# A change to a kernel

A Trainium2 kernel in raw Bass. Each change is traced through the code before it is run; then its result is given, and at the end why.

## The inputs

From the reference program:

~~~python
D_MODEL = 2048
BATCH = 1
SEQ = 256
DEPTH = 1
CHUNK = 64
D_MIX = D_MODEL
D_LRU = D_MIX // 2
N_LRU_HEADS = 8
LRU_HEAD_DIM = D_LRU // N_LRU_HEADS
D_SC = D_MIX - D_LRU
N_SC_GROUPS = 16
SC_GROUP_DIM = D_SC // N_SC_GROUPS
LRU_CONV_W = 4
SC_CONV_W = 3
RG_C = 8.0
D_FF = 5632
EPS = 1e-6
D_IN = 2 * D_LRU + 3 * D_SC
kernel_name = "hybrid_rglru_shortconv_macaron_block"
_drawn_inputs = setup_inputs
def setup_inputs(seed: int = 0) -> dict:
    key = jax.random.key(seed)
    ks = jax.random.split(key, 32)
    f32 = jnp.float32
    def nrm(k, shape, fan_in):
        return jax.random.normal(k, shape, f32) * (fan_in ** -0.5)
    def gain(k, shape):
        return 1.0 + 0.05 * jax.random.normal(k, shape, f32)
    L = DEPTH
    u = jax.random.uniform(ks[20], (L, D_LRU), f32, 0.9, 0.999)
    a0 = u ** (1.0 / RG_C)
    lam = jnp.log(a0) - jnp.log1p(-a0)
    return {
        "x": jax.random.normal(ks[0], (BATCH, SEQ, D_MODEL), f32),
        "ffn1_pre_g": gain(ks[1], (L, D_MODEL)),
        "ffn1_w_gate": nrm(ks[2], (L, D_MODEL, D_FF), D_MODEL),
        "ffn1_w_up": nrm(ks[3], (L, D_MODEL, D_FF), D_MODEL),
        "ffn1_w_down": nrm(ks[4], (L, D_FF, D_MODEL), D_FF),
        "ffn1_post_g": gain(ks[5], (L, D_MODEL)),
        "mix_pre_g": gain(ks[6], (L, D_MODEL)),
        "w_in": nrm(ks[7], (L, D_MODEL, D_IN), D_MODEL),
        "lru_conv_w": nrm(ks[8], (L, LRU_CONV_W, D_LRU), LRU_CONV_W),
        "lru_conv_b": 0.01 * jax.random.normal(ks[9], (L, D_LRU), f32),
        "lru_w_r": nrm(ks[10], (L, N_LRU_HEADS, LRU_HEAD_DIM, LRU_HEAD_DIM), LRU_HEAD_DIM),
        "lru_b_r": 0.01 * jax.random.normal(ks[11], (L, N_LRU_HEADS, LRU_HEAD_DIM), f32),
        "lru_w_i": nrm(ks[12], (L, N_LRU_HEADS, LRU_HEAD_DIM, LRU_HEAD_DIM), LRU_HEAD_DIM),
        "lru_b_i": 0.01 * jax.random.normal(ks[13], (L, N_LRU_HEADS, LRU_HEAD_DIM), f32),
        "lru_lambda": lam,
        "sc_conv_w": nrm(ks[14], (L, SC_CONV_W, D_SC), SC_CONV_W),
        "w_out": nrm(ks[15], (L, D_MIX, D_MODEL), D_MIX),
        "mix_post_g": gain(ks[16], (L, D_MODEL)),
        "ffn2_pre_g": gain(ks[17], (L, D_MODEL)),
        "ffn2_w_gate": nrm(ks[18], (L, D_MODEL, D_FF), D_MODEL),
        "ffn2_w_up": nrm(ks[19], (L, D_MODEL, D_FF), D_MODEL),
        "ffn2_w_down": nrm(ks[21], (L, D_FF, D_MODEL), D_FF),
        "ffn2_post_g": gain(ks[22], (L, D_MODEL)),
    }
def setup_inputs(seed=0):
    import zlib
    import numpy as np
    out = dict(_drawn_inputs(seed))
    spreads = {}
    factors = {'lru_conv_b': 3.309, 'lru_b_r': 64.0, 'lru_b_i': 52.549, 'ffn2_post_g': 3.577}
    for name, (base, spread) in spreads.items():
        noise = np.random.default_rng([zlib.crc32(name.encode()), seed]).standard_normal(out[name].shape)
        drawn = base * np.exp(spread * noise) if base else spread * noise
        out[name] = __import__('jax').numpy.asarray(drawn.astype(out[name].dtype))
    for name, factor in factors.items():
        out[name] = (out[name] * factor).astype(out[name].dtype)
    return out
~~~

## The kernel

This version passes the check below. Parts that the changes do not touch are left out, as marked.

~~~python
import concourse.bass as bass
from concourse import mybir
from contextlib import ExitStack
import math
P = 128
TOK = 2
W = 512
GK = 2
SLOTS = 4
EPS = 1e-6
def hybrid_block_kernel(nc, x, f1_pre, f1_wg, f1_wu, f1_wd, f1_post, mix_pre, w_in, conv_w, conv_b,
                        w_r, b_r, w_i, b_i, lam, sc_w, w_out, mix_post, f2_pre, f2_wg, f2_wu, f2_wd,
# ... lines 13 to 16 left out
    D, F = f1_wg.shape[1], f1_wg.shape[2]
# ... lines 18 to 21 left out
    T = TOK * P
    KD, KF = D // P, F // P
    MC = W // P
# ... lines 25 to 27 left out
    GP, GF = KD // GK, KF // GK
    assert x.shape == (1, T, D) and DIN == 5 * DL and 2 * DL == D and JC == 2 and HEADS == DL // P
    assert GP == 2 * SLOTS and GF == 22 and NC == 4
    four = [j % SLOTS for j in range(GP)]
# ... lines 32 to 37 left out
    before, uses, last_use, count = [], [], [None] * SLOTS, [0] * SLOTS
# ... lines 39 to 88 left out
    DU = GF - SLOTS
    NU = GF + DU
    KK = list(range(GF)) + [GF - 2, GF - 1]
    for k in range(SLOTS, GF - 2, 2):
        KK += [k + 1, k]
    DS = tuple(g for g, k in enumerate(KK) if k % 2 == 0 and (SLOTS + 2 if g < GF else SLOTS) <= k < GF - 2)
    ND, NF_D = len(DS), (GF - 2 - SLOTS) // 2
# ... lines 96 to 108 left out
    with ctx:
# ... lines 110 to 114 left out
        raw = sb("raw", [P, SLOTS, GK, W])
        w_hi = sb("w_hi", [P, SLOTS, GK, W], f32r)
        w_lo = sb("w_lo", [P, SLOTS, GK, W], f32r)
        xT_hi = sb("xT_hi", [P, KD, T], f32r)
        xT_lo = sb("xT_lo", [P, KD, T], f32r)
# ... lines 120 to 125 left out
        NB = 2 * KD + (TAPS_A + 4 + TAPS_B) * HEADS
        small_a = sb("small_a", [KD, P])
        small_b = sb("small_b", [NB, P])
        cst = sb("cst", [P, KD + NB])
# ... lines 130 to 154 left out
        x32, _ = at("x32", [P, KD, T], o)
# ... lines 156 to 161 left out
        ring = 4 * SLOTS * GK * W
        resid_at = ring_at + 3 * ring + 2 * 4 * KD * T
# ... lines 164 to 166 left out
        t_hi = [over("t_hi0", [P, 3, W], f32r, resid_at + 4 * TOK * D),
                over("t_hi1", [P, 3, W], f32r, region_at + 4 * KF * T + 4 * (KF - 2 * MC) * T)]
# ... lines 169 to 199 left out
        o = 4 * KD * T
        pad = TAPS_A - 1
        xc, o = at("xc", [P, MC, T], o)
        rr, o = at("rr", [P, MC, T], o)
        ii, o = at("ii", [P, MC, T], o)
        gl0, o = at("gl0", [P, MC, T], o)
        gl1, o = at("gl1", [P, MC, T], o)
        xpad, o = at("xpad", [P, MC, pad + T], o)
        assert o <= 4 * KF * T
        o = 4 * KF * T + 4 * KD * T
        aa, o = at("aa", [P, MC, T], o)
        bb, o = at("bb", [P, MC, T], o)
        cc, o = at("cc", [P, MC, T], o)
        yc, o = at("yc", [P, MC, T], o)
        yy, o = at("yy", [P, MC, T], o)
        w_ri, o = at("w_ri", [P, 2, HEADS, P], o)
        gl = (gl0, gl1)
        ps = ctx.enter_context(nc.psum_tensor("ps", [P, 8 * W], f32))
        XP, HD = 4, 6
        def bank(n, width=W, start=0):
            if isinstance(n, int):
                return ps[:, n * W + start:n * W + start + width]
            return ps[:, ds(n * W + start, width)]
        def columns(n, width=W):
            return slice(n * width, n * width + width) if isinstance(n, int) else ds(n * width, width)
        def part(t):
            return slice(t * P, t * P + P)
        raw_full = [sem(f"raw_full{s}") for s in range(SLOTS)]
# ... lines 228 to 248 left out
        blk_lo = sem("blk_lo")
# ... lines 250 to 345 left out
        def seven_sem(q, p):
            return seven_place(q, p) % 2
        def pair_count(f, q, p):
            units = [p in SEVEN[c] for c in range(HALVES)]
            return turns(q, 16 * sum(units[1:1 + TURN]), 16 * (sum(units) * f + sum(units[:q[1] + 1])))
        def raw_loads(c, p):
            return [32 if r in SEVEN[c] else 16 for r in range(p % 4, p + 1, 4)]
        def raw_count(f, q, p):
            halves = [sum(raw_loads(c, p % 4 + 4)) for c in range(HALVES)]
            return turns(q, sum(halves[1:1 + TURN]),
                         sum(halves) * f + sum(halves[:q[1]]) + sum(raw_loads(q[1], p)))
        def two_back(f, q, p):
            n = seven_place(q, p) - 2
            c = max(c for c in range(HALVES) if first_seven[c] <= n)
            return unit_count(f, (q[0], c), SEVEN[c][n - first_seven[c]])
        BLOCKS = [(0, 0), (0, 1), (1, 0), (1, 1), (0, 2), (0, 3), (1, 2), (1, 3)]
        NBLK = len(BLOCKS)
        CONV_W, CONV_B, B_R, B_I, LAM, SC_W = (
            3 * KD + HEADS * n for n in (0, TAPS_A, TAPS_A + 1, TAPS_A + 2, TAPS_A + 3, TAPS_A + 4))
        HI_FIRST = ("split:0 hi:0 split:1 hi:1 split:2 split:3 hi:2 hi:3 split:4 hi:4 split:5 hi:5 "
                    "split:6 split:7 hi:6 hi:7")
        LO_FIRST = HI_FIRST.replace("hi", "lo")
        HI = ("square:0 split:0 hi:0 split:1 split:2 square:1 hi:1 split:3 hi:2 hi:3 split:4 hi:4 "
              "split:5 hi:5 split:6 split:7 hi:6 hi:7")
        LO = ("part:0 part:1 post:0 update:0 update:1 split:0 lo:0 split:1 post:1 split:2 update:2 lo:1 update:3 "
              "lo:2 update:4 lo:3 bank:0 update:5 split:4 lo:4 bank:1 update:6 lo:5 split:6 "
              "update:7 split:7 lo:6 lo:7")
        POOL_SPLITS = ((), (3, 5), (3, 5))
        def order(steps):
            return [(what, int(n)) for what, n in (step.split(":") for step in steps.split())]
        PHASE = ("up1", "in", "up2")
        Z = [(kind, jc) for kinds in (("gate", "lru"), ("c", "x", "b")) for jc in range(JC) for kind in kinds]
        Z_COL = {kind: n * DL for n, kind in enumerate(("lru", "gate", "b", "c", "x"))}
        NZ = len(Z)
        Z_SCALE = {(q + 1, 3 if q else 5): q for q in range(NZ)}
        Z_TAKE = {(q + 2, 0): q for q in range(NZ - 1)}
        del Z_TAKE[8, 0]
        Z_TAKE[8, 3] = 6
        Z_TAKE[NZ, 5] = NZ - 1
        Y_PART = {(6, 6): 0, (8, 0): 1, (8, 5): 2, (NZ, 5): 3}
        block = ctx.enter_context(nc.Block())
        @block.sync
        def _(sync):
            def load(pl, j, src):
                s = pl.slot(j)
                if not pl.first(j):
                    sync.wait_ge(lo_ready, pl.freed(j))
                sync.dma_start(raw[:, s], src).then_inc(raw_full[s], 16)
            def load_gain(g, first=0, end=D):
                sync.dma_start(gpost[:, first:end], g[:, first:end].broadcast_to([P, end - first])).then_inc(gpost_in, 16)
            def load_small_b():
                row = 0
                for a, n in ((mix_pre[0].rearrange("(k p) -> k p", p=P), KD), (f2_pre[0].rearrange("(k p) -> k p", p=P), KD)):
# ... lines 399 to 406 left out
            def load_chunk(pl, w, c, js):
                for j in js:
                    load(pl, j, w[:, GK * j:GK * j + GK, columns(c)])
            def ffn(f):
# ... lines 411 to 419 left out
                for j in range(GP):
                    load_chunk(Place(up + GP), w_up, 0, [j])
                    if f == 1 and j == 3:
                        sync.wait_ge(resid_new, 2 * NBLK)
# ... lines 424 to 429 left out
                for g in range(NU):
# ... lines 431 to 437 left out
                    k, b = GK * KK[g], d_raw[d_place(g)]
# ... lines 439 to 444 left out
                    else:
                        sync.dma_start(b.rearrange("p (k n) c -> p k (n c)", k=GK),
                                       w_down[:, k:k + GK, first:first + 2 * W]).then_inc(d_full[g % 4], 16)
                pl = Place(down)
                for j in range(2 * SLOTS):
                    if j < SLOTS:
                        if j % 2 == 0:
                            sync.wait_ge(d_used, d_count(f, NU - 4 + j // 2))
                        sync.dma_start(raw[:, pl.slot(j)], w_down[:, GK * j:GK * j + GK, columns(2)]
                                       ).then_inc(raw_full[pl.slot(j)], 16)
                    else:
                        load(pl, j, w_down[:, GK * (j - SLOTS):GK * (j - SLOTS) + GK, columns(3)])
                    if j == SLOTS - 1:
# ... lines 458 to 461 left out
            def load_half(f, w, q):
                it, c = q
                for p in range(GP):
                    if c == 0 and p < 4:
# ... lines 466 to 468 left out
                        elif p == 0:
                            sync.wait_ge(blk_sq, NBLK * (2 * f + 1))
# ... lines 471 to 477 left out
                    if seven(q, p):
# ... lines 479 to 483 left out
                        sync.dma_start(raw_u[:, B12], w[:, GK * p + 1, cols(1, 1)]).then_inc(pair_raw[p], 16)
                    if q[1] or p >= 4:
                        sync.wait_ge(unit_used, unit_count(f, q, p - 4))
                    if seven(q, p):
                        sync.dma_start(raw_u[:, B21:B22 + 1].rearrange("p n c -> p (n c)"),
                                       w[:, GK * p, cols(0, 2)]).then_inc(unit_raw[p % 4], 16)
                        sync.dma_start(raw_u[:, B11], w[:, GK * p + 1, cols(0, 1)]).then_inc(unit_raw[p % 4], 16)
                    else:
                        sync.dma_start(raw_u.rearrange("p (k n) c -> p k (n c)", k=GK),
                                       w[:, GK * p:GK * p + GK, cols(0, 2)]).then_inc(unit_raw[p % 4], 16)
# ... lines 494 to 510 left out
            for n in range(TOK * NC):
                t, c = n // NC, n % NC
                sync.wait_ge(resid_new, 2 * NBLK + n + 1)
                sync.dma_start(out_v[:, t, columns(c)], resid[:, t, columns(c)]).then_inc(stored, 16)
            sync.wait_ge(stored, 16 * TOK * NC)
        @block.gpsimd
        def _(pool):
            pool.memset(power[:], -0.5).then_inc(pool_set, 1)
            pool.memset(sums[:, 0, :, NC - 1:NC], D * EPS).then_inc(eps_set, 1)
            pool.memset(ident[:], 0.0).then_inc(pool_set, 1)
            pool.wait_ge(pool_set, 2)
            pool.affine_select(out=ident[:], in_=ident[:], compare_op=ALU.not_equal, fill=1.0, base=0,
                               pattern=[[-1, P]], channel_multiplier=1).then_inc(pool_set, 1)
            def splits(r):
                pl = Place(starts[PHASE[r]])
                for j in POOL_SPLITS[r]:
                    pool.wait_ge(hi_ready, pl.count(j))
                    pool.wait_ge(lo_ready, pl.count(j - 1))
                    s = pl.slot(j)
                    pool.tensor_tensor(w_lo[:, s], raw[:, s], w_hi[:, s].bitcast(f32), ALU.subtract
                                       ).then_inc(lo_ready, 1)
            def pre(r):
                pool.wait_ge(mean_pre, r + 1)
                pool.tensor_tensor(rstd[:, 1, :], mean[:, 1, :], power[:], ALU.pow).then_inc(rstd_pre, 1)
            def forms(f):
                for k, (t, c) in enumerate(BLOCKS):
                    pool.wait_ge(blk_lo, NBLK * 2 * f + k + 1)
                    tiles = slice(MC * c, MC * c + MC)
                    pool.tensor_tensor(x32[:, tiles, part(t)], xT_hi[:, tiles, part(t)].bitcast(f32),
                                       xT_lo[:, tiles, part(t)].bitcast(f32), ALU.add).then_inc(x32_done, 1)
                pool.wait_ge(x32_done, NBLK * (f + 1))
                def form(name, p):
                    return xf32[:, FORM[p, name]:FORM_END:6, 1]
                def tile(p, k, t):
                    return x32[:, 2 * p + k:KD:4, part(t)]
                base = NF * f
                pool.tensor_tensor(form("D1", 0), tile(0, 1, 0), tile(0, 1, 1), ALU.subtract).then_inc(form_sum, 1)
                pool.tensor_tensor(xf32[:, FORM[0, "D2"], 1], x32[:, 0, part(0)], x32[:, 0, part(1)], ALU.subtract
                                   ).then_inc(form_sum, 1)
                pool.tensor_tensor(form("D1", 1), tile(1, 1, 0), tile(1, 1, 1), ALU.subtract).then_inc(form_sum, 1)
                pre(2 * f)
                pool.tensor_tensor(form("D2", 1), tile(1, 0, 0), tile(1, 0, 1), ALU.subtract).then_inc(form_sum, 1)
                pool.tensor_tensor(form("S1", 0), tile(0, 1, 1), tile(0, 0, 1), ALU.add).then_inc(form_sum, 1)
                pool.wait_ge(form_sum, base + 5)
                pool.tensor_tensor(form("S2", 0), form("S1", 0), tile(0, 1, 0), ALU.subtract).then_inc(form_sum, 1)
                pair_sum(f, 0, 2)
            def pair_sum(f, q, p):
                first = W + 2 * W * (q // 2)
                pool.wait_ge(pair_raw[p], pair_count(f, (0, q), p))
                pool.dma_start(unit(u_raw, p)[:, B12], ffn_w[f][q % 2][:, GK * p + 1, first:first + W],
# ... lines 561 to 568 left out
            def second_lo(f, q):
                b, lo, hi = unit(u_raw, 1), unit(u_lo, 1), unit(u_hi, 1)
                pool.wait_ge(unit_hi, unit_count(f, (0, q), 1))
                pool.wait_ge(t_lo_done, seven_count(f, (0, q), 0))
                pool.tensor_tensor(lo[:, 0:2], b[:, 0:2], hi[:, 0:2].bitcast(f32), ALU.subtract)
                pool.tensor_tensor(lo[:, 2:4], b[:, 2:4], hi[:, 2:4].bitcast(f32), ALU.subtract).then_inc(pool_lo, 1)
            def down_pairs(f):
                for g in DS:
# ... lines 577 to 580 left out
                    pool.dma_start(d_raw[d_place(g)][:, B12], ffn_w[f][2][:, GK * KK[g] + 1, first:first + W],
# ... lines 582 to 594 left out
        def _(act):
# ... lines 596 to 600 left out
            def split(pl, j):
# ... lines 602 to 628 left out
            def block_hi(r, k):
                t, c = BLOCKS[k]
                act.wait_ge(blk_xp, NBLK * r + k + 1)
                for m in range(MC):
                    f = MC * c + m
                    ins = sc.activation(xT_hi[:, f, part(t)], bank(2 * c + t, P, m * P), ACT.Copy,
                                        scale=cst[:, r * KD + f:r * KD + f + 1])
                ins.then_inc(blk_hi, 1)
            def block_squares(r, j):
                for k in (2 * j, 2 * j + 1):
                    t, c = BLOCKS[k]
                    if r:
                        act.wait_ge(resid_new, NBLK * (r - 1) + k + 1)
                    if k or r:
                        act.wait_ge(blk_sq, NBLK * r + k)
                    sc.activation(act_g[:, t], resid[:, t, columns(c)], ACT.Square,
                                  accum_out=sums[:, 1, t, c:c + 1]).then_inc(blk_sq, 1)
            def hand_over(r):
                pl = Place(starts[PHASE[r]])
                act.wait_ge(cst_ready, min(r, 1) + 1)
                for what, n in order(HI_FIRST if r == 0 else HI):
                    if what == "split":
                        split(pl, n)
                    elif what == "hi":
# ... lines 653 to 655 left out
            def hidden_copy(f, r, src, first, t):
                act.wait_ge(hid_xp, r)
                tiles = slice(first, first + MC) if isinstance(first, int) else ds(first, MC)
                sc.copy(hT32[:, tiles, part(t)], bank(src).rearrange("p (m q) -> p m q", q=P)).then_inc(hT_out, 1)
            def pair_copy(f, q, n, src=XB):
# ... lines 661 to 664 left out
                first = MC * (1 + 2 * i + k)
                if not isinstance(it, int):
                    r, first = it * (TURN * TOK) + r, it * (TURN * MC) + first
# ... lines 668 to 673 left out
            def first_chunks(f):
                pl = Place(starts[f"up{f + 1}"])
                for j in range(GP, 2 * GP):
# ... lines 677 to 681 left out
                    split(pl, j)
# ... lines 683 to 754 left out
            def hidden_hi(f, b):
                r = ROUNDS * f + (TOK if b == 0 else TOK + 2 * TOK * ((b + 1) // 2))
                act.wait_ge(hT_out, r)
                tiles = slice(MC * b, MC * b + MC)
                sc.copy(hT_hi[:, tiles], hT32[:, tiles]).then_inc(hT_hi_done, 1)
            def summed_chunks(g0, n_groups, hook):
                with act.Fori(0, NC - 1) as it:
                    pl = Place(g0 + n_groups, it, n_groups)
                    for j in range(n_groups):
# ... lines 764 to 767 left out
                        split(pl, j)
            def ffn(f):
# ... lines 770 to 818 left out
                for j in range(SLOTS):
                    split(last, j)
                first_sum_out(f, 1)
                for j in range(SLOTS, 2 * SLOTS):
                    split(last, j)
# ... lines 824 to 877 left out
            def gates(jc, what, ms):
                for m in ms:
                    hd = jc * MC + m
                    if what == "sigmoid":
# ... lines 882 to 884 left out
                        sc.activation(rr[:, m], bank(HD + m % 2, T), ACT.Sigmoid, bias=cst[:, B_R + hd:B_R + hd + 1])
                        sc.activation(ii[:, m], bank(HD + m % 2, T, T), ACT.Sigmoid,
                                      bias=cst[:, B_I + hd:B_I + hd + 1]).then_inc(head_sig, 1)
# ... lines 888 to 893 left out
                if what == "root":
                    act.wait_ge(tanh_done, MC * (jc + 1))
# ... lines 896 to 905 left out
            def mixer_steps(q, j):
# ... lines 907 to 914 left out
                if (q, j) in Y_PART:
                    n = Y_PART[q, j]
                    act.wait_ge(y_ready, n + 1)
                    sc.copy(hT_hi[:, MC * n:MC * n + MC, :], yy[:]).then_inc(y_hi, 1)
            ffn(0)
            hand_over(1)
            for q in range(1, NZ):
                for j in range(GP):
                    mixer_steps(q, j)
                    split(Place(starts["in"] + GP * q), j)
            for j in range(GP):
                mixer_steps(NZ, j)
                split(Place(starts["out"]), j)
# ... lines 928 to 932 left out
        def _(dve):
            ve = nc.vector
            steps = [0]
            def chain(ins):
                steps[0] += 1
                ins.then_inc(step, 1)
                dve.wait_ge(step, steps[0])
            def split(pl, j):
                s = pl.slot(j)
                dve.wait_ge(hi_ready, pl.count(j))
                ve.tensor_tensor(w_lo[:, s], raw[:, s], w_hi[:, s].bitcast(f32), ALU.subtract
                                 ).then_inc(lo_ready, 1)
            def gain_bank(d, n, t):
# ... lines 946 to 948 left out
                ve.scalar_tensor_tensor(out=out, in0=bank(n * 2 + t), scalar=math.sqrt(D if d == 1 else D / 4),
                                        in1=gpost[:, columns(n)], op0=ALU.mult, op1=ALU.mult).then_inc(fg_done, 1)
            def part_sum(d, t):
                dve.wait_ge(sq_done, TOK * NC * d + TOK * (NC - 2) + t + 1)
                dve.wait_ge(eps_set, 1)
                ve.reduce_sum(tot[:, 0, t:t + 1], sums[:, 0, t, 0:NC], axis=AX.X).then_inc(tot_post, 1)
            def post_norm(d, t):
                dve.wait_ge(root_post, TOK * d + t + 1)
                ve.reciprocal(rstd[:, 0, t:t + 1], root[:, t:t + 1]).then_inc(rstd_post, 1)
            def update(d, n, t, c):
                dve.wait_ge(rstd_post, TOK * d + t + 1)
                if d != 1:
                    dve.wait_ge(resid_back, 32 * (d // 2 + 1))
                    if c < 2:
                        dve.wait_ge(kept_out, 2 * TOK * (d // 2) + TOK * c + t + 1)
                dve.wait_ge(fg_done, TOK * NC * d + TOK * c + t + 1)
                ve.scalar_tensor_tensor(out=resid[:, t, columns(c)], in0=bank(2 * c + t),
                                        scalar=rstd[:, 0, t:t + 1], in1=resid[:, t, columns(c)],
                                        op0=ALU.mult, op1=ALU.add).then_inc(resid_new, 1)
            def block_lo(r, k):
                t, c = BLOCKS[k]
                dve.wait_ge(blk_hi, NBLK * r + k + 1)
                for m in range(MC):
                    f = MC * c + m
                    ins = ve.scalar_tensor_tensor(out=xT_lo[:, f, part(t)], in0=bank(2 * c + t, P, m * P),
                                                  scalar=cst[:, r * KD + f:r * KD + f + 1],
                                                  in1=xT_hi[:, f, part(t)].bitcast(f32),
                                                  op0=ALU.mult, op1=ALU.subtract)
                ins.then_inc(blk_lo, 1)
            def hand_over(r):
                pl = Place(starts[PHASE[r]])
                for what, n in order((LO_FIRST, LO, LO)[r]):
                    if what == "split":
                        if n - 1 in POOL_SPLITS[r]:
                            dve.wait_ge(lo_ready, pl.count(n - 1))
                        split(pl, n)
                    elif what == "lo":
                        block_lo(r, n)
                    elif what == "post":
                        post_norm(r - 1, n)
                    elif what == "part":
                        part_sum(r - 1, n)
                    elif what == "bank":
                        gain_bank(r - 1, NC - 1, n)
                    else:
                        update(r - 1, n, *BLOCKS[n])
            def pre_norm(r):
                dve.wait_ge(blk_sq, NBLK * (r + 1))
                ve.reduce_sum(tot[:, 1, :], sums[:, 1, :, 0:NC], axis=AX.X).then_inc(tot_pre, 1)
                dve.wait_ge(tot_pre, r + 1)
                ve.tensor_scalar(mean[:, 1, :], tot[:, 1, :], 1 / D, EPS, ALU.mult, ALU.add).then_inc(mean_pre, 1)
            def hidden(f):
                dve.wait_ge(w_used, starts[f"up{f + 1}"] + 2 * GP)
                dve.wait_ge(silu_done, TOK * (f + 1))
                for t in range(TOK):
                    ve.scalar_tensor_tensor(out=hid[:, t], in0=bank(2 + t), scalar=rstd[:, 1, t:t + 1],
                                            in1=act_g[:, t], op0=ALU.mult, op1=ALU.mult).then_inc(hid_done, 1)
            def pair_hidden(f, q, t):
                dve.wait_ge(act_ready, lin(q, 1, TOK * PAIRS * f + t))
                dve.wait_ge(evac, lin(q, EVAC, EVAC * (HALVES * f + 1)))
                ve.scalar_tensor_tensor(out=half(q)[t][:], in0=half(q)[t][:], scalar=rstd[:, 1, t:t + 1],
                                        in1=half((0, 0))[t][:], op0=ALU.mult, op1=ALU.mult).then_inc(pair_hid, 1)
            def hidden_lo(f, b):
# ... lines 1012 to 1014 left out
                tiles = slice(MC * b, MC * b + MC)
                ve.tensor_tensor(hT_lo[:, tiles], hT32[:, tiles], hT_hi[:, tiles].bitcast(f32), ALU.subtract
                                 ).then_inc(hT_lo_done, 1)
            def fourth_sum(f):
                dve.wait_ge(form_sum, NF * f + 6)
                ve.tensor_tensor(xf32[:, FORM[0, "S4"]:FORM_END:6, 1], x32[:, 0:KD:4, part(0)],
                                 xf32[:, FORM[0, "S2"]:FORM_END:6, 1], ALU.subtract).then_inc(form_sum, 1)
            def sums_of_unit_3(f):
# ... lines 1023 to 1025 left out
                ve.tensor_tensor(one("S1"), x32[:, 7, part(1)], x32[:, 6, part(1)], ALU.add).then_inc(form_sum, 1)
                dve.wait_ge(form_sum, NF * f + 8)
                ve.tensor_tensor(one("S2"), one("S1"), x32[:, 7, part(0)], ALU.subtract).then_inc(form_sum, 1)
                dve.wait_ge(form_sum, NF * f + 9)
                ve.tensor_tensor(one("S4"), x32[:, 6, part(0)], one("S2"), ALU.subtract).then_inc(form_sum, 1)
            def form_lo_of(f, *ns):
                for n in ns:
# ... lines 1033 to 1035 left out
                    ve.tensor_tensor(xf[:, FORMS[n], 1], xf32[:, FORMS[n], 1], xf[:, FORMS[n], 0].bitcast(f32),
                                     ALU.subtract).then_inc(form_lo, 1)
            FORMS_AT = {GP + 5: (0, 1), GP + 6: (2,), GP + 7: (3,)}
            def first_chunks(f):
                pl = Place(starts[f"up{f + 1}"])
                for j in range(GP, 2 * GP):
# ... lines 1042 to 1045 left out
                    split(pl, j)
                    form_lo_of(f, *FORMS_AT.get(j, ()))
            def half_lo(f, q, p):
# ... lines 1049 to 1051 left out
                ve.tensor_tensor(unit(u_lo, p), unit(u_raw, p), unit(u_hi, p).bitcast(f32), ALU.subtract
                                 ).then_inc(unit_lo, 1)
            def half_sums(f, q, p):
# ... lines 1055 to 1062 left out
                ve.tensor_tensor(u[:, U2], b[:, B12], b[:, B22], ALU.subtract).then_inc(sums_done, 1)
                dve.wait_ge(sums_done, sums_count(f, q, p, 1))
                ve.tensor_tensor(u[:, V4:V3 + 1], b[:, B21:B11 + 1:2], u[:, U2:U2 + 1].broadcast_to([P, 2, W]),
                                 ALU.subtract).then_inc(sums_done, 1)
            def sums_lo(f, q, p):
                u = seven_sem(q, p)
                dve.wait_ge(t_hi_done, seven_count(f, q, p))
                ve.tensor_tensor(t_lo[:, u], tsum[:, u], t_hi[u][:].bitcast(f32), ALU.subtract).then_inc(t_lo_done, 1)
            def bank_sums(f, q, js):
                e = [product(q, b) for b in range(4)]
                base, banks = EVAC * HALVES * f, 5 * HALVES * f
                for j in js:
                    if j == 0:
                        dve.wait_ge(m1_out, lin(q, 1, HALVES * f + 1))
                        dve.wait_ge(bank_done, lin(q, 5, banks + 2))
                        ins = ve.tensor_tensor(e[1], bank(M6), e[0], ALU.add)
                    elif j == 1:
                        dve.wait_ge(evac, lin(q, EVAC, base + 1))
                        dve.wait_ge(unit_used, unit_count(f, q, LAST_SEVEN))
                        ins = ve.tensor_tensor(e[2], e[1], bank(M7), ALU.subtract)
                    elif j == 2:
                        dve.wait_ge(bank_done, lin(q, 5, banks + 4))
                        ins = ve.tensor_tensor(e[0], bank(M2), e[0], ALU.add)
                    elif j == 3:
                        dve.wait_ge(evac, lin(q, EVAC, base + 2))
                        ins = ve.tensor_tensor(e[1], bank(M3), e[1], ALU.subtract)
                    elif j == 4:
                        dve.wait_ge(bank_done, lin(q, 5, banks + 5))
                        ins = ve.tensor_tensor(e[3], bank(M5), e[2], ALU.subtract)
                    elif j == 5:
                        dve.wait_ge(evac, lin(q, EVAC, base + 4))
                        ins = ve.tensor_tensor(e[1], bank(M5), e[1], ALU.add)
                    else:
                        dve.wait_ge(evac, lin(q, EVAC, base + 5))
                        dve.wait_ge(unit_used, unit_count(f, q, GP - 1))
                        ins = ve.tensor_tensor(e[2], bank(M4), e[2], ALU.add)
                    ins.then_inc(evac, 1)
# ... lines 1100 to 1138 left out
            def summed_chunks(d, g0, n_groups, hook):
                with dve.Fori(0, NC - 1) as it:
                    for j in range(n_groups):
# ... lines 1142 to 1144 left out
                        split(Place(g0 + n_groups, it, n_groups), j)
            def ffn(f):
# ... lines 1147 to 1208 left out
                for j in range(SLOTS):
                    split(last, j)
# ... lines 1211 to 1213 left out
                for j in range(SLOTS, 2 * SLOTS):
                    split(last, j)
# ... lines 1216 to 1219 left out
            def down_form(f, n, late=False):
                units = D_FORMS[late]
                def tile(k, t):
                    first = GK * (SLOTS + 2 * units.start) + k
                    return hT32[:, first:first + 2 * GK * (units.stop - units.start - 1) + 1:2 * GK, part(t)]
# ... lines 1225 to 1233 left out
                if n == S1:
                    ins = ve.tensor_tensor(form(S1), tile(1, 1), tile(0, 1), ALU.add)
                elif n == S2:
                    ins = ve.tensor_tensor(form(S2), form(S1), tile(1, 0), ALU.subtract)
                elif n == S4:
                    ins = ve.tensor_tensor(form(S4), tile(0, 0), form(S2), ALU.subtract)
                else:
                    ins = ve.tensor_tensor(form(D1), tile(1, 0), tile(1, 1), ALU.subtract)
                ins.then_inc(d_form, 1)
            def down_form_lo(f, n, late=False):
                u = D_FORMS[late]
                dve.wait_ge(d_form_hi, 8 * f + 4 * late + n + 1)
                ve.tensor_tensor(xg[:, u, n, 1], xg32[:, u, n, 1], xg[:, u, n, 0].bitcast(f32), ALU.subtract
                                 ).then_inc(d_form_lo, 1)
            def down_lo(f, p):
# ... lines 1249 to 1252 left out
                ve.tensor_tensor(d_lo[n][:], d_raw[n][:], d_hi[n][:].bitcast(f32), ALU.subtract).then_inc(d_lo_done, 1)
            def down_sums(f, p):
# ... lines 1255 to 1266 left out
                ve.tensor_tensor(dsum[:, U2], b[:, B12], b[:, B22], ALU.subtract).then_inc(d_sums, 1)
                dve.wait_ge(d_sums, 2 * ds_count(f, p) - 1)
                ve.tensor_tensor(dsum[:, V4:V3 + 1], b[:, B21:B11 + 1:2], dsum[:, U2:U2 + 1].broadcast_to([P, 2, W]),
                                 ALU.subtract).then_inc(d_sums, 1)
            def down_sums_lo(f, p):
                dve.wait_ge(dsum_hi_done, ds_count(f, p))
                ve.tensor_tensor(dsum_lo[:], dsum[:], dsum_hi[:].bitcast(f32), ALU.subtract).then_inc(dsum_lo_done, 1)
            def down_rest(f, pair):
# ... lines 1275 to 1283 left out
                ve.tensor_tensor(n21, n12, total(N7), ALU.subtract).then_inc(rest_ready, 1)
                ve.tensor_tensor(n12, total(N5), n12, ALU.subtract).then_inc(rest_ready, 1)
                dve.wait_ge(rest_ready, done + 2)
                ve.tensor_tensor(n22, total(N5), n21, ALU.subtract).then_inc(rest_ready, 1)
            def add_rest(f, t, c):
# ... lines 1289 to 1295 left out
                elif c == 2:
                    dve.wait_ge(w_used, pl.count(SLOTS - 1))
# ... lines 1298 to 1301 left out
            def softplus(what):
                s, q, neg, w, w2 = (soft[:, n] for n in range(5))
                if what == "lambda":
                    dve.wait_ge(small_xp, 2)
                    ve.tensor_copy(cst[:, KD:], bank(7, NB)).then_inc(cst_ready, 1)
                    dve.wait_ge(cst_ready, 2)
                    lam_t = cst[:, LAM:LAM + HEADS]
                    chain(ve.tensor_scalar(neg, lam_t, -1.0, None, ALU.mult))
                    ve.tensor_tensor(s, lam_t, neg, ALU.min).then_inc(lam_neg, 1)
                elif what == "series":
                    dve.wait_ge(lam_sig, 1)
                    chain(ve.tensor_scalar(w, q, -1.0, 2.0, ALU.mult, ALU.add))
                    chain(ve.reciprocal(w, w))
                    chain(ve.tensor_tensor(w, w, q, ALU.mult))
                    chain(ve.tensor_tensor(w2, w, w, ALU.mult))
                    chain(ve.tensor_scalar(s, w2, 1 / 17, None, ALU.mult))
                    for k in range(7, 0, -1):
                        chain(ve.scalar_tensor_tensor(out=s, in0=s, scalar=1 / (2 * k + 1), in1=w2,
                                                      op0=ALU.add, op1=ALU.mult))
                else:
                    chain(ve.scalar_tensor_tensor(out=s, in0=s, scalar=1.0, in1=w, op0=ALU.add, op1=ALU.mult))
                    chain(ve.tensor_scalar(neg, neg, 0.0, 4.0, ALU.max, ALU.mult))
                    chain(ve.scalar_tensor_tensor(out=sp4[:], in0=s, scalar=8.0, in1=neg,
                                                  op0=ALU.mult, op1=ALU.add))
                    chain(ve.tensor_scalar(sp8n[:], sp4[:], -2.0, None, ALU.mult))
            def conv(dst, m, first_col, taps, weights, bias, done=None):
                for k in range(taps):
                    src = xpad[:, m, first_col + k:first_col + k + T]
                    wk = cst[:, weights + HEADS * k:weights + HEADS * k + 1]
                    if k == 0 and bias is not None:
                        ins = ve.tensor_scalar(dst[:, m], src, wk, bias, ALU.mult, ALU.add)
                    elif k == 0:
                        ins = ve.tensor_scalar(dst[:, m], src, wk, None, ALU.mult)
                    else:
                        ins = ve.scalar_tensor_tensor(out=dst[:, m], in0=src, scalar=wk, in1=dst[:, m],
                                                      op0=ALU.mult, op1=ALU.add)
                    if k == taps - 1 and done is not None:
                        ins.then_inc(done, 1)
                    else:
                        chain(ins)
            def lru_conv(jc, m):
                hd = jc * MC + m
                dve.wait_ge(z_taken, 2 * Z.index(("lru", jc)) + 2)
                if jc:
                    dve.wait_ge(head_mm, MC * jc)
                conv(xc, m, 0, TAPS_A, CONV_W + hd, cst[:, CONV_B + hd:CONV_B + hd + 1], xc_ready)
            def lru(jc, what):
                if what == "ix":
                    dve.wait_ge(head_sig, jc * MC + MC)
                    chain(ve.tensor_tensor(ii[:], ii[:], xc[:], ALU.mult))
                elif what == "b":
                    dve.wait_ge(sqrt_done, jc + 1)
                    chain(ve.scalar_tensor_tensor(out=bb[:], in0=aa[:], scalar=1.0, in1=bb[:],
                                                  op0=ALU.add, op1=ALU.mult))
                    chain(ve.tensor_tensor(bb[:], bb[:], ii[:], ALU.mult))
                elif what[0] == "s":
                    for m in (int(what[1]), int(what[1]) + 1):
                        chain(ve.tensor_tensor_scan(out=yc[:, m], data0=aa[:, m], data1=bb[:, m], initial=0.0,
                                                    op0=ALU.mult, op1=ALU.add))
                else:
                    if jc:
                        dve.wait_ge(y_lo, jc)
                    ve.tensor_tensor(yy[:], yc[:], gl[jc][:], ALU.mult).then_inc(y_ready, 1)
            def z_take(q):
# ... lines 1366 to 1373 left out
                for h in range(2):
                    src = bank(XP + h).rearrange("p (m q) -> p m q", q=T)
                    dst = slice(2 * h, 2 * h + 2)
                    if kind == "x":
                        ve.tensor_tensor(xpad[:, dst, pad:], src, cc[:, dst], ALU.mult).then_inc(z_taken, 1)
                    else:
                        ve.tensor_tensor(yy[:, dst], src, yc[:, dst], ALU.mult).then_inc(z_taken, 1)
# ... lines 1381 to 1383 left out
            def short_conv(jc, m):
                ft = jc * MC + m
# ... lines 1386 to 1388 left out
            LRU_CONV = {(Z.index(("lru", jc)) + 2, 1 + m): (jc, m) for jc in range(JC) for m in range(MC)}
# ... lines 1390 to 1395 left out
            def mixer_steps(q, j):
# ... lines 1397 to 1406 left out
                if (q, j) in Y_PART:
                    n = Y_PART[q, j]
                    dve.wait_ge(y_hi, n + 1)
                    ve.tensor_tensor(hT_lo[:, MC * n:MC * n + MC, :], yy[:],
                                     hT_hi[:, MC * n:MC * n + MC, :].bitcast(f32), ALU.subtract).then_inc(y_lo, 1)
            ve.memset(hT_lo[:, 0:GK, :].bitcast(f32), 0.0).then_inc(idle_set, 1)
            dve.wait_ge(small_xp, 1)
            ve.tensor_copy(cst[:, 0:KD], bank(6, KD)).then_inc(cst_ready, 1)
# ... lines 1415 to 1417 left out
            for q in range(1, NZ):
                for j in range(GP):
                    mixer_steps(q, j)
                    split(Place(starts["in"] + GP * q), j)
            for j in range(GP):
                mixer_steps(NZ, j)
                split(Place(starts["out"]), j)
# ... lines 1425 to 1428 left out
            for t in range(TOK):
                gain_bank(2, NC - 1, t)
                post_norm(2, t)
                for c in range(NC):
                    update(2, NC * t + c, t, c)
        @block.tensor
        def _(pe):
            te = nc.tensor
            def products(pl, j, hi, lo, kt, t, dst, start, stop, onto=False):
                s = pl.slot(j)
                for k in range(GK):
                    xh, xl = hi[:, kt + k, part(t)], lo[:, kt + k, part(t)]
                    te.matmul(dst, xh, w_hi[:, s, k], start=start and k == 0, stop=False, skip_group_check=onto)
                    te.matmul(dst, xh, w_lo[:, s, k], start=False, stop=False, skip_group_check=onto)
                    last = te.matmul(dst, xl, w_hi[:, s, k], start=False, stop=stop and k == GK - 1,
                                     skip_group_check=onto)
                return last
            def group(pl, j, hi, lo, jk, n_groups, banks):
                pe.wait_ge(lo_ready, pl.count(j))
                for t in range(TOK):
                    last = products(pl, j, hi, lo, GK * jk, t, banks[t], jk == 0, jk == n_groups - 1)
                last.then_inc(w_used, 1)
            def last_groups(pl, j0, hi, lo, n_groups, banks, at_group=None, r=None):
                for t in range(TOK):
                    for j in range(j0, n_groups):
                        if r and t == 1 and j == j0 + 2:
                            block_transpose(r, 0)
                        if t == 0:
                            if at_group:
                                at_group(j)
                            pe.wait_ge(lo_ready, pl.count(j))
                        last = products(pl, j, hi, lo, GK * j, t, banks[t], j == 0, j == n_groups - 1)
                        if t == TOK - 1:
                            last.then_inc(w_used, 1)
                    if t == 0:
                        last.then_inc(tok0_done, 1)
            def idle_products(n, tiles=GK):
                for _ in range(n):
                    te.matmul(bank(7, tiles * T), hT_lo[:, 0, part(0)],
                              hT_lo[:, 0:tiles, :].rearrange("p k n -> p (k n)"), start=True, stop=True)
            def block_transpose(r, k):
                t, c = BLOCKS[k]
                if r:
                    pe.wait_ge(resid_new, NBLK * (r - 1) + k + 1)
                else:
                    pe.wait_ge(x_in[k], 16)
                for m in range(MC):
                    last = te.transpose(bank(2 * c + t, P, m * P), resid[:, t, c * W + m * P:c * W + m * P + P],
                                        ident[:])
                last.then_inc(blk_xp, 1)
            def first_chunk(r):
                pl = Place(starts[PHASE[r]])
                def mm(k, h):
                    t, c = BLOCKS[k]
                    j = 2 * c + h
                    pe.wait_ge(lo_ready, pl.count(j))
                    pe.wait_ge(blk_lo, NBLK * r + k + 1)
                    last = products(pl, j, xT_hi, xT_lo, GK * j, t, bank(t), j == 0, j == GP - 1)
                    if t == TOK - 1:
                        last.then_inc(w_used, 1)
                if not r:
                    idle_products(6)
                    block_transpose(r, 0)
                block_transpose(r, 1)
                if not r:
                    idle_products(9, 1)
                mm(0, 0)
                mm(0, 1)
                block_transpose(r, 2)
                mm(1, 0)
                block_transpose(r, 3)
                mm(1, 1)
                for k in range(2, NBLK):
                    mm(k, 0)
                    if k + 2 < NBLK:
                        block_transpose(r, k + 2)
                    mm(k, 1)
            def summed_chunks(g0, n_groups, r):
                def chunk(pl, n, r=None):
                    banks = (bank(n * 2), bank(n * 2 + 1))
                    for j in range(n_groups - 4):
                        group(pl, j, hT_hi, hT_lo, j, n_groups, banks)
                    last_groups(pl, n_groups - 4, hT_hi, hT_lo, n_groups, banks, r=r)
                with pe.Fori(0, NC - 2) as it:
                    chunk(Place(g0 + n_groups, it, n_groups), it + 1)
                chunk(Place(g0 + (NC - 1) * n_groups), NC - 1, r)
            def hidden_transpose(f, t):
                pe.wait_ge(hid_done, TOK * (f + 1))
                if t:
                    pe.wait_ge(hT_out, ROUNDS * f + t)
                for m in range(MC):
                    last = te.transpose(bank(XB, P, m * P), hid[:, t, m * P:m * P + P], ident[:])
                last.then_inc(hid_xp, 1)
            def pair_transpose(f, q, n, dst):
# ... lines 1523 to 1526 left out
                for m in range(MC):
                    last = te.transpose(bank(dst, P, m * P), half((0, 1))[t][:, k, m * P:m * P + P], ident[:])
                last.then_inc(hid_xp, 1)
            def three(dst, xs, hi, lo, start, stop):
                te.matmul(dst, xs[0], hi, start=start, stop=False)
                te.matmul(dst, xs[0], lo, start=False, stop=False)
                return te.matmul(dst, xs[1], hi, start=False, stop=stop)
            def half_unit(f, q, p):
                c = q[1]
                a12, a22, a11, a21 = ((xT_hi[:, 2 * p + k, part(t)], xT_lo[:, 2 * p + k, part(t)])
# ... lines 1537 to 1614 left out
            def ffn(f):
# ... lines 1616 to 1620 left out
                for j in range(GP):
                    group(Place(up + GP), j, xT_hi, xT_lo, j, GP, (bank(2), bank(3)))
# ... lines 1623 to 1644 left out
            def down_unit(f, g):
                k0, first, last_of_pair = GK * KK[g], g in (0, GF), g == GF - 1
                a12, a22, a11, a21 = ((hT_hi[:, k0 + k, part(t)], hT_lo[:, k0 + k, part(t)])
                                      for k in range(GK) for t in range(TOK))
# ... lines 1649 to 1665 left out
                def form(n):
                    m = (KK[g] - SLOTS) // 2
# ... lines 1668 to 1678 left out
                if end and g > GF:
                    last.then_inc(n1_done, 1)
                three(d_bank(g, N2), a12, *b21, False, False)
                three(d_bank(g, N3), form(S4), *b22, False, g == NU - 1)
                three(d_bank(g, N5), form(S1), *b12, first, end)
                pe.wait_ge(dsum_lo_done, ds_count(f, g))
                last = three(d_bank(g, N6), form(S2), *sum_of(U2), first, end)
                if end:
                    last.then_inc(n6_done, 1)
                last = three(d_bank(g, N7), form(D1), *sum_of(V3), first, end)
                if end:
                    last.then_inc(n7_done, 1)
                three(d_bank(g, N4), a22, *sum_of(V4), False, False).then_inc(d_used, 1)
            def down_last(f, pl, r):
                for j in range(SLOTS):
                    pe.wait_ge(lo_ready, pl.count(j))
                    for t in range(TOK):
                        last = products(pl, j, hT_hi, hT_lo, GK * j, t, bank((N2, N4)[t]), False, j == SLOTS - 1)
                    last.then_inc(w_used, 1)
                for t in range(TOK):
                    pe.wait_ge(rest_added, TOK * NC * f + 2 * TOK + t + 1)
                    for j in range(SLOTS, 2 * SLOTS):
                        if r and t == 1 and j == SLOTS + 3:
                            block_transpose(r, 0)
                        if t == 0:
                            pe.wait_ge(lo_ready, pl.count(j))
                        last = products(pl, j, hT_hi, hT_lo, GK * (j - SLOTS), t, bank((N3, N8)[t]), False,
                                        j == 2 * SLOTS - 1, True)
                        if t == TOK - 1:
                            last.then_inc(w_used, 1)
                    if t == 0:
                        last.then_inc(tok0_done, 1)
            def z_transpose(q):
                pe.wait_ge(z_out, TOK * (q + 1))
                if q:
                    pe.wait_ge(z_taken, 2 * q)
                for t in range(TOK):
                    for m in range(MC):
                        last = te.transpose(bank(XP + m // 2, P, (m % 2) * T + t * P),
                                            hid[:, t, m * P:m * P + P], ident[:])
                last.then_inc(z_xp, 1)
            def head_products(jc, ms):
                for m in ms:
                    hd = jc * MC + m
                    pe.wait_ge(xc_ready, hd + 1)
                    pe.wait_ge(heads_in, 32)
# ... lines 1725 to 1736 left out
            te.transpose(bank(6, KD), small_a[:], ident[0:KD, 0:KD]).then_inc(small_xp, 1)
# ... lines 1738 to 1740 left out
            for q in range(1, NZ):
# ... lines 1742 to 1744 left out
                for j in range(GP):
                    group(pl, j, xT_hi, xT_lo, j, GP, (bank(2 * (q % 2)), bank(2 * (q % 2) + 1)))
# ... lines 1747 to 1784 left out
~~~

## The check

Each version is built for the chip and then run in the instruction-level simulator with its race detector on. The run must end, and the outputs must be finite and agree with the reference within bounds. A version can fail by a data race, a semaphore race, a deadlock, NaN or inf, wrong values, a read of memory that it has not written, or a refusal by the build. The simulator fills memory that was never written with NaN and refuses most reads of bytes that still belong to an earlier tile. The race detector takes semaphore waits and drains, with what follows from them, as order. Queue order serves between TensorE's matmuls and transposes, except in the row-tile case below; on another engine it does not order a compute instruction's write after an earlier compute instruction's read, whatever the distance. It also counts as data races, when nothing orders them, two engines on one PSUM bank and 32-partition quadrant, reads included; two matmuls from different row tiles of one tiling mode into one bank and quadrant; and two Pool instructions in which different Q7 cores both read or both write the same 16 partitions, the cores being counted from each operand's start partition. A wait on an engine's compute instruction covers its earlier compute instructions. Most reads of SBUF or PSUM bytes last written under another tensor's name are refused, padding included.

## Change 1, to the kernel above

~~~diff
--- before.py
+++ after.py
@@ -534,7 +534,7 @@
                 pool.tensor_tensor(rstd[:, 1, :], mean[:, 1, :], power[:], ALU.pow).then_inc(rstd_pre, 1)
             def forms(f):
                 for k, (t, c) in enumerate(BLOCKS):
-                    pool.wait_ge(blk_lo, NBLK * 2 * f + k + 1)
+                    pool.wait_ge(blk_lo, MC * (NBLK * 2 * f + k + 1))
                     tiles = slice(MC * c, MC * c + MC)
                     pool.tensor_tensor(x32[:, tiles, part(t)], xT_hi[:, tiles, part(t)].bitcast(f32),
                                        xT_lo[:, tiles, part(t)].bitcast(f32), ALU.add).then_inc(x32_done, 1)
@@ -970,11 +970,10 @@
                 dve.wait_ge(blk_hi, NBLK * r + k + 1)
                 for m in range(MC):
                     f = MC * c + m
-                    ins = ve.scalar_tensor_tensor(out=xT_lo[:, f, part(t)], in0=bank(2 * c + t, P, m * P),
-                                                  scalar=cst[:, r * KD + f:r * KD + f + 1],
-                                                  in1=xT_hi[:, f, part(t)].bitcast(f32),
-                                                  op0=ALU.mult, op1=ALU.subtract)
-                ins.then_inc(blk_lo, 1)
+                    ve.scalar_tensor_tensor(out=xT_lo[:, f, part(t)], in0=bank(2 * c + t, P, m * P),
+                                            scalar=cst[:, r * KD + f:r * KD + f + 1],
+                                            in1=xT_hi[:, f, part(t)].bitcast(f32),
+                                            op0=ALU.mult, op1=ALU.subtract).then_inc(blk_lo, 1)
             def hand_over(r):
                 pl = Place(starts[PHASE[r]])
                 for what, n in order((LO_FIRST, LO, LO)[r]):
@@ -1482,7 +1481,7 @@
                     t, c = BLOCKS[k]
                     j = 2 * c + h
                     pe.wait_ge(lo_ready, pl.count(j))
-                    pe.wait_ge(blk_lo, NBLK * r + k + 1)
+                    pe.wait_ge(blk_lo, MC * (NBLK * r + k) + GK * (h + 1))
                     last = products(pl, j, xT_hi, xT_lo, GK * j, t, bank(t), j == 0, j == GP - 1)
                     if t == TOK - 1:
                         last.then_inc(w_used, 1)
~~~

### Trace

1. The diff in order.
 - `forms`, on Pool: the `blk_lo` target becomes `MC * (NBLK * 2 * f + k + 1)`. It guards the reads of `xT_hi` and `xT_lo` that fill `x32`.
 - `block_lo`, on VectorE: each of the MC instructions now carries `.then_inc(blk_lo, 1)`, where only the last did. Operands are unchanged: out `xT_lo[:, f, part(t)]`, in0 `bank(2 * c + t, P, m * P)` in PSUM, in1 `xT_hi`.
 - `mm` in `first_chunk`, on TensorE: the target becomes `MC * (NBLK * r + k) + GK * (h + 1)`. It guards the matmuls that read `xT_lo` and write `bank(t)`.

2. Constants: P = 128 and W = 512, so MC = 4; GK = 2; `NBLK = len(BLOCKS)` = 8. One block now gives 4 increments and one round 32. After three rounds (r = 0, 1, 2) the total is 96. All the printed increments come from VectorE in program order, block 0 to 7, as `lo:0` to `lo:7` stand in LO_FIRST and in LO.

3. Pool hunk. Does the target still mean "block k of round 2f is complete"? For f = 0: k = 0 asks 4, k = 3 asks 16, k = 7 asks 32. For f = 1, round 2: k = 0 asks 4 * 17 = 68, which is the 64 of two rounds plus one block; k = 7 asks 96. Each is the count after the fourth instruction of block k, and `x32[:, tiles, part(t)]` reads just the four tiles of that block. The old count `16f + k + 1` scales by 4. This hunk is exact.

4. VectorE hunk. The four instructions of a block write four different tiles f = 4c + m and read four different 128-column parts of one bank. Nothing chains one to the next, so an increment on each changes no operand rule. The `dve.wait_ge(blk_hi, NBLK * r + k + 1)` still stands before all four, so ScalarE's reads of that bank and its `xT_hi` writes are over by then.

5. TensorE hunk, the operand side. `mm(k, h)` has j = 2c + h and `products` takes kt = GK * j = 4c + 2h, tiles 4c + 2h and 4c + 2h + 1. Those are m = 2h and 2h + 1 of the block.
 - mm(0, 0), r = 0: target 2, tiles 0 and 1. The second increment comes from m = 1, so both are written.
 - mm(0, 1): target 4, tiles 2 and 3. Met by m = 3.
 - mm(4, 0), block (0, 2): target 18, tiles 8 and 9. The 16 of four blocks plus two.
 - mm(7, 1), block (1, 3): target 32, tiles 14 and 15, the end of the round.
 - r = 2, mm(0, 0): target 66.
 So every `xT_lo` tile a matmul reads has been written. The operand reads close.

6. The same wait on the output side. What else did the old wait on the whole block protect? The matmuls write `bank(t)`, all 512 columns, since `bank` defaults to width W. The block's own source for `block_lo` is bank 2c + t. List them by k: block 0 (0, 0) source bank 0, destination bank 0; block 1 (0, 1) source 2, destination 0; block 2 (1, 0) source 1, destination 1; block 3 (1, 1) source 3, destination 1; block 4 (0, 2) source 4, destination 0; block 5 source 6, destination 0; block 6 (1, 2) source 5, destination 1; block 7 source 7, destination 1. Source and destination coincide for k = 0 and k = 2, where c = 0.

7. Block 0 by hand, r = 0. VectorE: `split:0`, then `lo:0` with m = 0 reading bank 0 columns 0 to 127 (blk_lo 1), m = 1 columns 128 to 255 (blk_lo 2), m = 2 columns 256 to 383 (3), m = 3 columns 384 to 511 (4). TensorE: `block_transpose(r, 1)` into bank 2, the idle products in bank 7, then mm(0, 0). Its second wait passes at blk_lo 2. Its first matmul then writes `bank(0)`, columns 0 to 511, with start true (`j == 0` and k == 0), while m = 2 and m = 3 may still be reading columns 256 to 511 of bank 0 on the same partitions.

8. Does another wait order m = 2 and m = 3 before that matmul? The first wait is `pe.wait_ge(lo_ready, pl.count(0))`. The body of `count` is left out, but the weight chunk in question is j = 0, whose split stands before `lo:0` in LO_FIRST; `split:1` stands after it, and only mm(0, 1) asks for j = 1. The wait inside `block_transpose(r, 1)` is on `x_in[1]`, a DMA. A wait on m = 1 covers what VectorE did earlier, never m = 2 or m = 3. No printed line orders them.

9. Is it a harmless overlap in different columns? No: the columns are the same bytes. Even disjoint columns would count, since the Trainium skill's PSUM page says a TensorE write and a VectorE access in one bank and 32-partition quadrant collide whatever the columns, and the hardware does not arbitrate. If the matmul lands first, m = 2 and m = 3 subtract from partial products instead of the transposed x, so `xT_lo` tiles 2 and 3 would also be wrong.

10. Block 2 repeats it: mm(2, 0) asks 10, and writes bank 1 with start true, while m = 2 and m = 3 of block 2 read bank 1. Its chunk j = 0 is long ready. Rounds 1 and 2 run the same code, with `split:0 lo:0` adjacent in LO, so the pair recurs there.

11. The remaining blocks: for k = 1, 3, 4, 5, 6, 7 the early half writes bank 0 or 1 while `block_lo` reads banks 2 to 7, so those are disjoint. Later transposes into banks 4 to 7 keep their places. No wait asks for more than is produced (the largest target, 96, is the total) or for later work than it did before, so no hang arises.

12. Weighing: counts and operands are right. The fault is the lost protection of bank 0 and then bank 1 against the matmul that overwrites the block's own source. It is met first at mm(0, 0) of round 0 and lies in the order itself, so the race detector should report it before any value is compared. The forecast is a data race on PSUM bank 0 between TensorE's write and VectorE's reads; wrong values would be its consequence.

Verdict before the run: it fails with a data race (chance of passing: 3 in 100).

### Result

The version failed with a data race.

~~~text
PsumBankConflict: PSUM bank conflict (core 0): PE WRITE(ps) and the earlier DVE READ(ps) both use PSUM bank 0, partitions 0-31, and nothing orders them: the earlier instruction is DVE instruction #7 and engine PE is only synchronized with DVE instructions through #5.
Prior Instruction I-4467 : DVE TensorScalarPtr out=[dt.float32r@xT_lo_set+768:[[4096, 128], [1, 128]]] in=[dt.float32@ps_set+384:[[4096, 128], [1, 128]], dt.float32@cst_set+3:[[136, 128], [1, 1]], dt.float32@xT_hi_set+768:[[4096, 128], [1, 128]]] op0=AluOpType.mult reverse0=False op1=AluOpType.subtract reverse1=False apply_transpose=False is_tensor_scalar_addr=False is_scalar_tensor_tensor=True is_tensor_tensor_scan=False negate_second_output=False  update:S[blk_lo]++1
Current Instruction I-7671 :  PE Matmult wait:S[blk_lo]>=2 out=[dt.float32@ps_set:[[4096, 128], [1, 512]]] in=[dt.float32r@w_hi_set:[[4096, 128], [1, 512]], dt.float32r@xT_hi_set:[[4096, 128], [1, 128]]] start_tensor_calc=True stop_tensor_calc=False tile_size=(128, 128) tile_position=(0, 0) 
~~~

## Trying a fix

Steps 6 to 8 found this fault. The prior read, `ps_set+384` into `xT_lo_set+768`, is m = 3 of block 0, DVE #7; the current matmul's `blk_lo>=2` reaches only #5, m = 1. Blocks with c = 0 must again wait for all MC reads; block 2 repeats the slip.

~~~diff
--- before.py
+++ after.py
@@ -1482,5 +1482,5 @@
                     j = 2 * c + h
                     pe.wait_ge(lo_ready, pl.count(j))
-                    pe.wait_ge(blk_lo, MC * (NBLK * r + k) + GK * (h + 1))
+                    pe.wait_ge(blk_lo, MC * (NBLK * r + k) + (GK * (h + 1) if c else MC))
                     last = products(pl, j, xT_hi, xT_lo, GK * j, t, bank(t), j == 0, j == GP - 1)
                     if t == TOK - 1:
~~~

Blocks 0 and 2 now wait for counts 4 and 12 of their round before either half, so every read of banks 0 and 1 precedes the matmul there. The other six keep the half-block wait, and their sources lie in banks 2 to 7. No target exceeds 96, and no wait asks for later work than the original did. The remaining risk is a left-out line that relied on the old `blk_lo` count or its fuller order. Chance of passing: 90 in 100.

The patched version passed the check.

The run confirms the first try's cause and patch. The fault is cured: only `mm(0, 0)` and `mm(2, 0)` ask for more than before, and each needs it, because its bank is still a source. They give up the early start; the six other blocks keep theirs. The one line was tested for both blocks together, and not on a chip.

## Why change 1 failed

The deciding rule is the check's, and the Trainium skill's PSUM page has it too: a TensorE write and a VectorE read may not share a bank and 32-partition quadrant unordered. Before the change, the single increment after the fourth instruction made `NBLK * r + k + 1` cover every read of the block. The page measures wrong reads and `PSUM_COLLISION`, and here the bytes overlap as well, so a chip would likely be harmed (not run).

The trace in hindsight. Steps 6 and 7 decided it, by listing source bank against destination bank and by the target of 2. One clause of step 8 is false, without harm to its conclusion: `mm(0, 1)` is not the only one to ask for j = 1, since block 2 is (1, 0) and `mm(2, 1)` asks for it too, but that comes after `mm(0, 0)`. Step 8 rested on the left-out body of `count`; the message settles that no other wait ordered the reported read. The pair on bank 1 (step 10) and the repeats in rounds 1 and 2 were not reported by a run of their own; the patched version's wait covers them as well.

To carry over. When a wait on a whole block is split into finer counts because the operands allow it, check what the old wait also protected: here the matmul's output bank was still the source that the later instructions of the block were reading.
